# A change to a kernel

A Trainium2 kernel in Tile. Each change is traced through the code before it is run; then its result is given, and at the end why.

## The inputs

From the reference program:

~~~python
D_MODEL = 1024
BATCH = 1
SEQ = 1024
DEPTH = 1
N_NSA_HEADS = 8
N_KV_HEADS = 2
GQA_GROUP = N_NSA_HEADS // N_KV_HEADS
HEAD_DIM = 64
NSA_WIDTH = N_NSA_HEADS * HEAD_DIM
KV_WIDTH = N_KV_HEADS * HEAD_DIM
N_BRANCHES = 3
N_GATES = N_BRANCHES * N_NSA_HEADS
CMP_BLOCK = 32
CMP_STRIDE = 16
CMP_HIDDEN = 4 * HEAD_DIM
SLC_BLOCK = 64
SLC_TOPK = 16
N_LOCAL_BLOCKS = 2
WINDOW = 512
Q_BLOCK = 128
GMLP_WIDTH = D_MODEL - NSA_WIDTH
N_GMLP_GROUPS = 8
GMLP_GROUP_DIM = GMLP_WIDTH // N_GMLP_GROUPS
GMLP_CHUNK = 128
IN_WIDTH = NSA_WIDTH + 6 * KV_WIDTH + N_GATES + 2 * GMLP_WIDTH
D_FF = ((8 * D_MODEL + 3 * 256 - 1) // (3 * 256)) * 256
N_BUCKETS = 32
REL_MAX_DISTANCE = 128
RMS_EPS = 1e-6
LN_EPS = 1e-5
kernel_name = "nsa_gmlp_parallel_hybrid"
gather_blocks = jax.vmap(jax.vmap(lambda blocks, ix: blocks[ix]))
_drawn_inputs = setup_inputs
def setup_inputs(seed: int = 0) -> dict:
    key = jax.random.key(seed)
    ks = jax.random.split(key, 20)
    f32 = jnp.float32
    L = DEPTH
    def nrm(k, shape, scale):
        return jax.random.normal(k, shape, f32) * scale
    def gain(k, shape):
        return 1.0 + 0.05 * jax.random.normal(k, shape, f32)
    return {
        "x": nrm(ks[0], (BATCH, SEQ, D_MODEL), 1.0),
        "rel_bias": nrm(ks[1], (N_BUCKETS, N_NSA_HEADS), 0.5),
        "norm_mix_pre": gain(ks[2], (L, D_MODEL)),
        "norm_mix_post": gain(ks[3], (L, D_MODEL)),
        "norm_ffn_pre": gain(ks[4], (L, D_MODEL)),
        "norm_ffn_post": gain(ks[5], (L, D_MODEL)),
        "w_in": nrm(ks[6], (L, D_MODEL, IN_WIDTH), D_MODEL ** -0.5),
        "cmp_pos_k": nrm(ks[7], (L, CMP_BLOCK, HEAD_DIM), 0.1),
        "cmp_w1_k": nrm(ks[8], (L, CMP_BLOCK * HEAD_DIM, CMP_HIDDEN), (CMP_BLOCK * HEAD_DIM) ** -0.5),
        "cmp_w2_k": nrm(ks[9], (L, CMP_HIDDEN, HEAD_DIM), CMP_HIDDEN ** -0.5),
        "cmp_pos_v": nrm(ks[10], (L, CMP_BLOCK, HEAD_DIM), 0.1),
        "cmp_w1_v": nrm(ks[11], (L, CMP_BLOCK * HEAD_DIM, CMP_HIDDEN), (CMP_BLOCK * HEAD_DIM) ** -0.5),
        "cmp_w2_v": nrm(ks[12], (L, CMP_HIDDEN, HEAD_DIM), CMP_HIDDEN ** -0.5),
        "gmlp_ln_g": gain(ks[13], (L, GMLP_WIDTH)),
        "gmlp_ln_b": nrm(ks[14], (L, GMLP_WIDTH), 0.02),
        "gmlp_w_s": nrm(ks[15], (L, N_GMLP_GROUPS, GMLP_CHUNK, GMLP_CHUNK), GMLP_CHUNK ** -0.5),
        "gmlp_b_s": gain(ks[16], (L, N_GMLP_GROUPS, GMLP_CHUNK)),
        "w_out": nrm(ks[17], (L, D_MODEL, D_MODEL), D_MODEL ** -0.5),
        "w_gate_up": nrm(ks[18], (L, D_MODEL, 2 * D_FF), D_MODEL ** -0.5),
        "w_down": nrm(ks[19], (L, D_FF, D_MODEL), D_FF ** -0.5),
    }
def setup_inputs(seed=0):
    import zlib
    import numpy as np
    out = dict(_drawn_inputs(seed))
    spreads = {}
    factors = {'cmp_pos_k': 8.0, 'gmlp_ln_b': 6.888}
    for name, (base, spread) in spreads.items():
        noise = np.random.default_rng([zlib.crc32(name.encode()), seed]).standard_normal(out[name].shape)
        drawn = base * np.exp(spread * noise) if base else spread * noise
        out[name] = jnp.asarray(drawn.astype(out[name].dtype))
    for name, factor in factors.items():
        out[name] = (out[name] * factor).astype(out[name].dtype)
    return out
~~~

## The kernel

This version passes the check below. Parts that the changes do not touch are left out, as marked.

~~~python
from contextlib import ExitStack
import numpy as np
import concourse.bass as bass
import concourse.tile as tile
from concourse import mybir
from concourse._compat import with_exitstack
F32 = mybir.dt.float32
F32R = mybir.dt.float32r
BF16 = mybir.dt.bfloat16
AF = mybir.ActivationFunctionType
ALU = mybir.AluOpType
PSUM = bass.MemoryType.PSUM
DRAM = bass.MemoryType.DRAM
P = 128
S = 1024
D = 1024
NT = S // P
KD = D // P
H = 8
G = 2
R = 4
DH = 64
NCMP = 63
DFF = 2816
NF = DFF // P
BW = 272
BIG = 1.0e30
BIGI = 1.0e29
RMS_EPS = 1e-6
LN_EPS = 1e-5
C_Q, C_KC, C_VC, C_KS, C_VS, C_KW, C_VW, C_GATE, C_U, C_V = (
    0, 512, 640, 768, 896, 1024, 1152, 1280, 1304, 1816)
A_CHUNKS = {
# ... lines 34 to 60 left out
def trunk_kernel(ctx, tc, x, rel_bias, norm_mix_pre, norm_mix_post, norm_ffn_pre, norm_ffn_post, w_in,
# ... lines 62 to 67 left out
    def pool(name, bufs, side=None, **kw):
        if side is not None:
            kw["side"] = side
        g = tc.tile_pool(name=name, bufs=bufs, reuse_waits="tile", **kw)
        return g, g.__enter__()
    def close(g):
        if isinstance(g, Ring):
            for p, _ in g.stack[::-1]:
                close(p)
        else:
            g.__exit__(None, None, None)
    class Ring:
        def __init__(self, name, n, side=None, **kw):
            self.stack = [pool(f"{name}{i}", 1, side, **kw) for i in range(n)]
            self.pools = list(self.stack)
            self.turn = 0
        def tile(self, shape, dtype, name):
            p = self.pools[self.turn % len(self.pools)][1]
            self.turn += 1
            return p.tile(shape, dtype, name=name)
    const = ctx.enter_context(tc.tile_pool(name="const", bufs=1))
    small = ctx.enter_context(tc.tile_pool(name="small", bufs=4))
    rings = {}
    psp = {}
    dram = ctx.enter_context(tc.tile_pool(name="dram", bufs=1, space=DRAM))
    TAGS = {"a": 3, "t": 3, "p": 1, "w": 1}
    turns = {}
    def turn(key, tags):
        n = turns.get(key, 0)
        turns[key] = n + 1
        return bank(tags[n % len(tags)])
    def bank(tag):
        return psp[tag][1].tile([P, 512], F32, name="ps_" + tag)
    for tag in ("a", "w", "t", "p"):
        psp[tag] = pool("ps_" + tag, TAGS[tag], space=PSUM)
    for tag in ("whi", "wlo"):
        rings[tag] = Ring(tag, 8)
    state = {"dma": 0}
    def dma(out_, in_):
        state["dma"] ^= 1
        nc.sync.dma_start(out=out_, in_=in_)
    ident = const.tile([P, P], F32, name="ident")
    mhalf = const.tile([P, 1], F32, name="mhalf")
    nc.gpsimd.memset(mhalf, -0.5)
    act_warm = const.tile([P, 1], F32, name="act_warm")
    nc.scalar.activation(act_warm, mhalf, AF.Square)
    gates = const.tile([P, NT, 24], F32, name="gates")
    def fl(ap):
        return ap.bitcast(F32)
    def bcast_load(dst, vec, q=nc.scalar):
        n = vec.shape[0]
        src = bass.AP(tensor=vec.tensor, offset=vec.offset, ap=[[0, P], [1, n]])
        q.dma_start(out=dst, in_=src)
    def wload(src, raw=None, leng=None):
        shp = [P] + list(src.shape[1:])
        if raw is None:
            raw = state["raw"].tile([P, 1024], F32, name="raw")
        n = int(np.prod(shp[1:]))
        def view(t):
            v = t[:, :n]
            return v.rearrange("p (a b) -> p a b", b=shp[2]) if len(shp) == 3 else v
        dma(view(raw), src)
        hi = rings["whi"].tile([P, 1024], F32R, name="whi")
        lo = rings["wlo"].tile([P, 1024], F32R, name="wlo")
        nc.gpsimd.tensor_scalar(hi[:, :n], raw[:, :n], 1.0, 1.0, op0=ALU.mult, op1=ALU.mult)
        (leng or nc.vector).tensor_tensor(lo[:, :n], raw[:, :n], fl(hi[:, :n]), op=ALU.subtract)
        return view(hi), view(lo)
    def split(hi, lo, src, heng="act", leng="dve"):
        if heng == "act":
            nc.scalar.copy(hi, src)
        elif heng == "dve":
            nc.vector.tensor_copy(hi, src)
        else:
            nc.gpsimd.tensor_scalar(hi, src, 1.0, 1.0, op0=ALU.mult, op1=ALU.mult)
        e = nc.vector if leng == "dve" else nc.gpsimd
        e.tensor_tensor(lo, src, fl(hi), op=ALU.subtract)
    def rstd_of(ss, n, eps):
        ms = small.tile([P, 1], F32, name="ms")
        nc.vector.tensor_scalar(ms, ss, 1.0 / n, eps, op0=ALU.mult, op1=ALU.add)
        r = small.tile([P, 1], F32, name="rstd")
        nc.gpsimd.tensor_tensor(r, ms, mhalf, op=ALU.pow)
        return r
    def mm3(ps, sh, sl, mh, ml, first, last):
        nc.tensor.matmul(ps, sh, mh, start=first, stop=False)
        nc.tensor.matmul(ps, sh, ml, start=False, stop=False)
        nc.tensor.matmul(ps, sl, mh, start=False, stop=last)
    q_scr = dram.tile([H, DH, S], F32, name="q_scr")
    gm_scr = dram.tile([2, NT, P, 4, P], F32, name="gm_scr")
    h1_scr = dram.tile([NT, P, D], F32, name="h1_scr")
    h2_scr = [dram.tile([P, KD, 512], F32, name=f"h2_scr{half}") for half in range(2)]
    r_scr = dram.tile([H, 400], F32, name="r_scr")
    hid_scr = dram.tile([2, NF, P, 512], F32, name="hid_scr")
    s_scr = dram.tile([H, P, 400], F32, name="s_scr")
    w_in_v = w_in[0].rearrange("(k p) c -> p k c", p=P)
    g_xT, xh, xl = [], [], []
    for half in range(2):
        g_, xTp = pool(f"xTp{half}", 1, "left")
        g_xT.append(g_)
        xh.append(xTp.tile([P, KD, 512], F32R, name=f"xTh{half}"))
        xl.append(xTp.tile([P, KD, 512], F32R, name=f"xTl{half}"))
    def xT(t):
        ts = slice((t % 4) * P, (t % 4 + 1) * P)
        return xh[t // 4][:, :, ts], xl[t // 4][:, :, ts]
    g_raw, state["raw"] = pool("raw", 2, "left")
    g_gm, gmp = pool("gmp", 1, "right")
    BUF4 = 5
    def t4(name, dtype=F32):
        return gmp.tile([P, 1024], dtype, name=name, tag="t4", bufs=BUF4)
    zvh = gmp.tile([P, 4, 512], F32R, name="zvh")
    zvl = gmp.tile([P, 4, 512], F32R, name="zvl")
    gu = gmp.tile([P, 4, 512], F32, name="gu")
    wsh = gmp.tile([P, H, P], F32R, name="wsh")
    wsl = gmp.tile([P, H, P], F32R, name="wsl")
    lng = gmp.tile([P, 512], F32, name="lng")
    lnb = gmp.tile([P, 512], F32, name="lnb")
    bst = const.tile([P, H], F32, name="bst")
    gpre = gmp.tile([P, D], F32, name="gpre")
    def norm_transpose(xt, g_bc, evac, tmp_pool):
        ss = small.tile([P, 1], F32, name="ss")
        xs = tmp_pool()
        nc.scalar.activation(xs, xt, AF.Square, accum_out=ss)
        r = rstd_of(ss, D, RMS_EPS)
        for b in range(2):
            cs = slice(b * 512, (b + 1) * 512)
            nc.vector.scalar_tensor_tensor(xs[:, cs], xt[:, cs], r, g_bc[:, cs], op0=ALU.mult, op1=ALU.mult)
        for b in range(2):
            ps = bank("t")
            for c in range(4):
                nc.tensor.transpose(ps[:, c * P:(c + 1) * P], xs[:, (4 * b + c) * P:(4 * b + c + 1) * P], ident)
            evac(b, ps.rearrange("p (a b) -> p a b", b=P))
    def norm_in(t):
        tok = slice(t * P, (t + 1) * P)
        xt = t4("xt")
        dma(xt, x[tok, :])
        if t == 0:
            bcast_load(gpre, norm_mix_pre[0])
            nc.sync.dma_start(out=ident, in_=eye)
        dh, dl = xT(t)
        norm_transpose(xt, gpre, lambda b, ps: split(dh[:, 4 * b:4 * b + 4, :], dl[:, 4 * b:4 * b + 4, :], ps),
                       lambda: t4("xs"))
    norm_in(0)
    norm_in(1)
    def proj_weights(c0):
        ts = []
        for kk in range(4):
            h_, l_ = wload(w_in_v[:, 2 * kk:2 * kk + 2, c0:c0 + 512])
            ts += [(h_[:, i], l_[:, i]) for i in range(2)]
        return ts
    wv = proj_weights(C_V)
    wu = proj_weights(C_U)
    bcast_load(lng, gmlp_ln_g[0], nc.sync)
    bcast_load(lnb, gmlp_ln_b[0], nc.sync)
    gffn = const.tile([P, KD], F32, name="gffn")
    def prep_spatial():
        gn = const.tile([KD, P], F32, name="gffn_nat")
        nc.scalar.dma_start(out=gn, in_=norm_ffn_pre[0].rearrange("(k p) -> k p", p=P))
        ps = bank("t")
        nc.tensor.transpose(ps[:, :KD], gn, ident[:KD, :KD])
        nc.vector.tensor_copy(gffn, ps[:, :KD])
        wn = t4("ws_nat")
        wn_v = wn.rearrange("p (g s) -> p g s", s=P)
        nc.scalar.dma_start(out=wn_v, in_=gmlp_w_s[0].rearrange("g t s -> t g s"))
        nc.gpsimd.affine_select(out=wn_v, in_=wn_v, pattern=[[0, H], [-1, P]], compare_op=ALU.is_ge,
                                fill=0.0, base=0, channel_multiplier=1)
        for b in range(2):
            ps = bank("t")
            for c in range(4):
                nc.tensor.transpose(ps[:, c * P:(c + 1) * P], wn_v[:, 4 * b + c, :], ident)
            split(wsh[:, 4 * b:4 * b + 4, :], wsl[:, 4 * b:4 * b + 4, :], ps.rearrange("p (a b) -> p a b", b=P))
        bs_nat = const.tile([H, P], F32, name="bs_nat")
        nc.scalar.dma_start(out=bs_nat, in_=gmlp_b_s[0])
        ps = bank("t")
        nc.tensor.transpose(ps[:, :H], bs_nat, ident[:H, :H])
        nc.vector.tensor_copy(bst, ps[:, :H])
    for half in range(2):
        for n in range(4):
            t = half * 4 + n
            tok = slice(t * P, (t + 1) * P)
            if t + 2 < NT:
                norm_in(t + 2)
            ps = bank("a")
            for k in range(KD):
                mm3(ps, xT(t)[0][:, k, :], xT(t)[1][:, k, :], wv[k][0], wv[k][1], k == 0, k == KD - 1)
            tmp = t4("gv")
            gv, cv = tmp[:, :512], tmp[:, 512:]
            s1 = small.tile([P, 1], F32, name="s1")
            nc.scalar.activation(gv, ps, AF.Gelu_apprx_tanh, accum_out=s1)
            mean = small.tile([P, 1], F32, name="mean")
            nc.vector.tensor_scalar(mean, s1, 1.0 / 512, None, op0=ALU.mult)
            nc.vector.tensor_scalar(cv, gv, mean, None, op0=ALU.subtract)
            s2 = small.tile([P, 1], F32, name="s2")
            nc.scalar.activation(gv, cv, AF.Square, accum_out=s2)
            r = rstd_of(s2, 512, LN_EPS)
            nc.vector.scalar_tensor_tensor(gv, cv, r, lng, op0=ALU.mult, op1=ALU.mult)
            nc.gpsimd.tensor_tensor(gv, gv, lnb, op=ALU.add)
            split(zvh[:, n, :], zvl[:, n, :], gv)
            ps = bank("w")
            for k in range(KD):
                mm3(ps, xT(t)[0][:, k, :], xT(t)[1][:, k, :], wu[k][0], wu[k][1], k == 0, k == KD - 1)
            nc.scalar.activation(gu[:, n, :], ps, AF.Gelu_apprx_tanh)
        if half == 0:
            prep_spatial()
        for g in range(8):
            cs = slice(g * 64, (g + 1) * 64)
            ps = bank("a")
            mm3(ps[:, :256], wsh[:, g, :], wsl[:, g, :], zvh[:, :, cs], zvl[:, :, cs], True, True)
            nc.vector.scalar_tensor_tensor(gu[:, :, cs], ps[:, :256].rearrange("p (n d) -> p n d", d=64),
                                           bst[:, g:g + 1], gu[:, :, cs], op0=ALU.add, op1=ALU.mult)
        for n in range(4):
            t = half * 4 + n
            ps = bank("t")
            for c in range(4):
                nc.tensor.transpose(ps[:, c * P:(c + 1) * P], gu[:, n, c * P:(c + 1) * P], ident)
            gmt = t4("gmt", F32R)
            split(gmt[:, :512], gmt[:, 512:], ps)
            for hl in range(2):
                nc.sync.dma_start(out=gm_scr[hl, t], in_=fl(gmt[:, hl * 512:(hl + 1) * 512]).rearrange(
                    "p (a b) -> p a b", b=P))
    close(g_gm)
    g_u, up_ = pool("U", 1, "left")
    U = up_.tile([P, G, S], F32, name="U")
    g_k, kp = pool("kp", 1, "right")
    KL = 64 + 2 * S
    kt_ = [kp.tile([P, KL], F32R, name=f"kt{g}") for g in range(G)]
    vch = kp.tile([64, G, P], F32R, name="vch")
    g_cm, cmpool = pool("cmp", 1, "right")
    bh = cmpool.tile([P, 16, G, 64], F32R, name="bh")
    bl = cmpool.tile([P, 16, G, 64], F32R, name="bl")
    def proj_t(c0, evac):
        h_, l_ = wload(w_in_v[:, :, c0:c0 + P])
        for hf in range(2):
            ps = turn("proj", "aaaw")
            ts = slice(hf * 512, (hf + 1) * 512)
            for k in range(KD):
                mm3(ps, h_[:, k, :], l_[:, k, :], xh[hf][:, k, :], xl[hf][:, k, :], k == 0, k == KD - 1)
            evac(ps, hf)
    def evac_u(ps, hf):
        for g in range(G):
            src = ps[64 * g:64 * g + 64, :]
            nc.scalar.copy(U[0:64, g, hf * 512:(hf + 1) * 512], src)
            if hf == 0:
                nc.vector.tensor_copy(U[64:128, g, 0:511], src[:, 1:512])
            else:
                nc.vector.tensor_copy(U[64:128, g, 511:1023], src)
    def evac_k(base):
        def f(ps, hf):
            for g in range(G):
                src = ps[64 * g:64 * g + 64, :]
                cs = slice(base + hf * 512, base + (hf + 1) * 512)
                nc.scalar.copy(kt_[g][0:64, cs], src)
                nc.vector.tensor_tensor(kt_[g][64:128, cs], src, fl(kt_[g][0:64, cs]), op=ALU.subtract)
        return f
    def compress(w1, w2, pos, which):
        pn = cmpool.tile([16, P], F32, name="pos_nat", bufs=2)
        nc.scalar.dma_start(out=pn, in_=pos[0].rearrange("(kt jj) d -> kt (jj d)", jj=2))
        ps = bank("t")
        nc.tensor.transpose(ps[:, :16], pn, ident[:16, :16])
        posT = cmpool.tile([P, 16], F32, name="posT", bufs=2)
# ... lines 326 to 335 left out
        ps = bank("p")
# ... lines 337 to 342 left out
        hid = cmpool.tile([P, 256], F32, name="chid", bufs=1)
        nc.scalar.activation(hid, ps[:, :256], AF.Gelu_apprx_tanh)
        ps = bank("t")
        for c in range(2):
            nc.tensor.transpose(ps[:, c * P:(c + 1) * P], hid[:, c * P:(c + 1) * P], ident)
        hT = cmpool.tile([P, 2, 2, P], F32R, name="chidT", bufs=1)
        split(hT[:, 0], hT[:, 1], ps[:, :256].rearrange("p (a b) -> p a b", b=P))
        w2r = cmpool.tile([P, 2, DH], F32, name="w2r", bufs=1)
        nc.scalar.dma_start(out=w2r, in_=w2[0].rearrange("(k p) d -> p k d", p=P))
        w2s = cmpool.tile([P, 2, 2, DH], F32R, name="w2s", bufs=1)
        split(w2s[:, 0], w2s[:, 1], w2r)
        ps = bank("p")
# ... lines 355 to 376 left out
    vt = vp.tile([P, NT, 2, G, P], F32R, name="vt")
    B = vp.tile([P, H, BW], F32, name="B")
    C = vp.tile([P, H, P], F32, name="C")
    MW = vp.tile([P, P], F32, name="MW")
    nc.scalar.dma_start(out=MW, in_=window_edge)
    g_bp, bp = pool("bp", 1, "right")
    tab = bp.tile([32, H], F32, name="tab")
    nc.scalar.dma_start(out=tab, in_=rel_bias)
    esb = bp.tile([32, 400], F32, name="esb")
    nc.scalar.dma_start(out=esb, in_=bucket_sel)
    mrow = bp.tile([H, 400], F32, name="mrow")
    nc.scalar.dma_start(out=mrow, in_=causal_row)
    ps = bank("p")
# ... lines 390 to 401 left out
    def evac_q(m):
        def f(ps, hf):
            qs = qp.tile([P, 512], F32, name="qs")
            nc.scalar.mul(qs, ps, -0.125)
            nc.sync.dma_start(out=q_scr[2 * m:2 * m + 2, :, hf * 512:(hf + 1) * 512].rearrange("h d t -> (h d) t"),
                              in_=qs)
        return f
# ... lines 409 to 411 left out
    for k0, k1 in ((0, 3), (3, 6), (6, 8)):
        n = (k1 - k0) * 280
        raw = state["raw"].tile([P, 1024], F32, name="raw")
        whi = rings["whi"].tile([P, 1024], F32R, name="whi")
        wlo = rings["wlo"].tile([P, 1024], F32R, name="wlo")
# ... lines 417 to 423 left out
        ps = turn("vproj", "wpt")
        for k in range(KD):
            mm3(ps[:, :280], xT(t)[0][:, k, :], xT(t)[1][:, k, :], vw[k][0], vw[k][1], k == 0, k == KD - 1)
        src = ps[:, :256].rearrange("p (a d) -> p a d", d=DH)
        dst = vt[:, t].rearrange("p b g c -> p (b g) c")
# ... lines 429 to 437 left out
    for g_ in reversed(g_xT):
        close(g_)
    g_at = []
    at = {}
# ... lines 442 to 447 left out
        g_, at[nm] = pool("at_" + nm, 1, "left")
        g_at.append(g_)
    bc = {}
    def load_bc():
        bc["post"] = at["late"].tile([P, D], F32, name="gpost")
        bcast_load(bc["post"], norm_mix_post[0])
    def load_q(i, g, pr):
        qr = at["q"].tile([P, 2, P], F32, name="qr", bufs=2)
        h0 = g * R + 2 * pr
        for dup in range(2):
            nc.sync.dma_start(out=qr[64 * dup:64 * dup + 64],
                              in_=q_scr[h0:h0 + 2, :, i * P:(i + 1) * P].rearrange("h d t -> d h t"))
        qt = at["q"].tile([P, 2, 2, P], F32R, name="qt", bufs=4)
        split(qt[:, 0], qt[:, 1], qr, "pool", "pool")
        return qt
    TILES = [7, 6, 5, 4, 3, 2, 1, 0]
# ... lines 464 to 469 left out
    def load_wo(n):
        for k in range(len(wo), min(KD, len(wo) + n)):
            raw = at["late"].tile([P, D], F32, name="wo_raw", tag="xt" if k % 2 else "h1", bufs=1)
            wo.append(wload(w_out_v[:, k, :], raw, WOE))
    wout_args = {}
    HP = 100
    OPJ = (1, 0)
    WO0, WO1, WON, WOE = 1, 5, 2, nc.gpsimd
    PRE = (1, 1)
    def output_proj(i):
# ... lines 480 to 482 left out
        gmh = at["late"].tile([P, 2, 4, P], F32R, name="gmh", bufs=1)
        for hl in range(2):
            nc.gpsimd.dma_start(out=gmh[:, hl], in_=gm_scr[hl, i])
        xt = at["late"].tile([P, D], F32, name="xt", tag="xt", bufs=1)
        nc.sync.dma_start(out=xt, in_=x[i * P:(i + 1) * P, :])
        s2 = small.tile([P, 2], F32, name="s2o")
        h1 = at["late"].tile([P, D], F32, name="h1", tag="h1", bufs=1)
        for nh in range(2):
# ... lines 491 to 498 left out
        ss = small.tile([P, 1], F32, name="ss")
        nc.vector.tensor_tensor(ss, s2[:, 0:1], s2[:, 1:2], op=ALU.add)
        r = rstd_of(ss, D, RMS_EPS)
        for nh in range(2):
            cs = slice(nh * 512, (nh + 1) * 512)
            nc.vector.scalar_tensor_tensor(h1[:, cs], h1[:, cs], r, bc["post"][:, cs], op0=ALU.mult, op1=ALU.mult)
# ... lines 505 to 507 left out
    def pre_ffn(i, h1, xt):
        ss = small.tile([P, 1], F32, name="ss")
        nc.scalar.activation(xt, h1, AF.Square, accum_out=ss)
        r = rstd_of(ss, D, RMS_EPS)
        nc.scalar.activation(xt, h1, AF.Copy, scale=r)
        for b in range(2):
# ... lines 514 to 516 left out
            tl = at["late"].tile([P, 4, P], F32, name="h2s", bufs=2)
# ... lines 518 to 520 left out
    for ti, i in enumerate(TILES):
# ... lines 522 to 524 left out
        mixh = at["mix"].tile([P, 4, P], F32R, name="mixh", bufs=2)
        mixl = at["mix"].tile([P, 4, P], F32R, name="mixl", bufs=2)
        for g in range(G):
            for pr in range(2):
# ... lines 529 to 539 left out
                sums = small.tile([P, 2, 3], F32, name="sums")
                with tc.high_priority(HP):
                    for hh in range(2):
                        r = pr * 2 + hh
                        h = g * R + r
                        L = at["L"].tile([P, 64 + S + 640], F32, "L")
                        pts.append(L)
                        mm = small.tile([P, 8], F32, name="mm", bufs=6)
                        def logits(c0, c1):
                            ps = bank("a")
                            w = max(256, c1 - c0)
                            nc.tensor.matmul(ps[:, :w], qt[:, 0, hh, :], kt_[g][:, c0:c0 + w], start=True, stop=False)
                            nc.tensor.matmul(ps[:, :w], qt[:, 1, hh, :], kt_[g][:, c0:c0 + w], start=False, stop=True)
                            return ps
                        def biased(dst, src, b, init, col):
                            nc.vector.tensor_tensor_reduce(dst, src, b, scale=1.0, scalar=init, op0=ALU.add, op1=ALU.min,
                                                           accum_out=mm[:, col:col + 1])
                        def plain(dst, src, init, col):
                            nc.vector.tensor_scalar(dst, src, 1.0, init, op0=ALU.mult, op1=ALU.min,
                                                    accum_out=mm[:, col:col + 1])
# ... lines 560 to 597 left out
                wts = small.tile([P, 2, 3], F32, name="wts")
# ... lines 599 to 611 left out
                for gi, grp in enumerate(groups):
# ... lines 613 to 619 left out
                    ph = at["pt"].tile([P, 512], F32R, name="ph", bufs=3)
                    pl = at["pt"].tile([P, 512], F32R, name="pl", bufs=3)
# ... lines 622 to 627 left out
                tmp = at["o"].tile([64, 256], F32, name="otmp", bufs=1)
                nc.scalar.copy(tmp, pv[64:128, :256])
                os_ = at["o"].tile([P, P], F32, name="os", bufs=1)
                for hh in range(2):
                    nc.vector.tensor_tensor(os_[64 * hh:64 * hh + 64, :], pv[0:64, hh * P:(hh + 1) * P],
                                            tmp[:, hh * P:(hh + 1) * P], op=ALU.add)
                split(mixh[:, g * 2 + pr, :], mixl[:, g * 2 + pr, :], os_)
        wout_args[i] = (mixh, mixl)
    pre_ffn(TILES[-1], *output_proj(TILES[-1]))
    for g_ in reversed(g_at):
        close(g_)
    close(g_v)
    close(g_k)
    close(rings["wlo"])
    close(rings["whi"])
    fbanks = None
    def acc_bank():
        if fbanks is None:
            return turn("plain", "awap")
        return fbanks.tile([P, 512], F32, name="fb")
    HK = KD // 2
    PF_T1, PF_T2, PF_T3, PF_T4 = 2, 2, 2, 2
    g_b = []
    bps = {}
    for tag in ("r1t4", "b22", "b12t3", "t1", "t2", "b11", "b21"):
        g_, bps[tag] = pool("ffn_" + tag, 1, "right")
        g_b.append(g_)
    def btile(tag, dtype=F32R):
        return bps[tag].tile([P, 2, HK, 512], dtype, name="b_" + tag, tag=tag)
    opp = Ring("ffn_ops", 12, "left")
    g_rw, rwp = pool("ffn_raw", 3, "left")
    g_sl, slp = pool("ffn_sil", 5, "left")
    g_x0, x0p = pool("ffn_x0", 1, "left")
    def bsplit(dst, src, k, pool_from=HK):
        split(dst[:, 0, k], dst[:, 1, k], src, "act", "dve" if k < pool_from else "pool")
    def h2_load(dst, half):
        for a in range(2):
            for kq in range(2):
                k = a * HK + 2 * kq
                nc.sync.dma_start(out=dst[:, a, 2 * kq:2 * kq + 2], in_=h2_scr[half][:, k:k + 2, :])
    raw1 = btile("r1t4", F32)
    h2_load(raw1, 1)
    b12 = btile("b12t3")
    b22 = btile("b22")
    wgu = w_gate_up[0].rearrange("(k p) c -> p k c", p=P)
    def load_w(r, m, fp, a):
        c0 = m * DFF + fp * 256
        nc.sync.dma_start(out=r, in_=wgu[:, a * HK:(a + 1) * HK, c0:c0 + 256])
    def load_pair(m, fp):
        rs = []
        for a in range(2):
            rs.append(rwp.tile([P, HK, 256], F32, name="wraw"))
            load_w(rs[a], m, fp, a)
        return rs
    def operand(src, o=None, heng="act", leng="dve"):
        if o is None:
            o = opp.tile([P, 2, HK, P], F32R, name="op")
        split(o[:, 0], o[:, 1], src, heng, leng)
        return o
    def product(ps, a, b):
        for k in range(HK):
            mm3(ps, a[:, 0, k], a[:, 1, k], b[:, 0, k], b[:, 1, k], k == 0, k == HK - 1)
    def hid_out(f, half, sil):
        nc.sync.dma_start(out=hid_scr[half, f], in_=sil)
    praw = bps["b11"].tile([P, 2, 2, HK, 256], F32, name="plain_raw", tag="b11")
    pop = bps["t1"].tile([P, 4, 2, HK, P], F32R, name="plain_op", tag="t1")
    plain = {}
    for m in range(2):
        for a in range(2):
            load_w(praw[:, m, a], m, 0, a)
    for j in range(2):
        for m in range(2):
            plain[m, j] = [operand(praw[:, m, a, :, j * P:(j + 1) * P], pop[:, 2 * m + a] if j == 0 else None)
                           for a in range(2)]
    for a, dst in enumerate((b12, b22)):
        for k in range(HK):
            bsplit(dst, raw1[:, a, k], k)
    def plain_pass(half, blo, bhi):
        for j in range(2):
            sil = slp.tile([P, 512], F32, name="sil")
            for m in range(2):
                ps = acc_bank()
                for k in range(KD):
                    a, b = plain[m, j][k // HK], (blo, bhi)[k // HK]
                    kk = k % HK
                    mm3(ps, a[:, 0, kk], a[:, 1, kk], b[:, 0, kk], b[:, 1, kk], k == 0, k == KD - 1)
                if m == 0:
                    nc.scalar.activation(sil, ps, AF.Silu)
                else:
                    nc.vector.tensor_tensor(sil, ps, sil, op=ALU.mult)
            hid_out(j, half, sil)
    plain_pass(1, b12, b22)
    for tag in ("p", "t", "w", "a"):
        close(psp[tag][0])
    fbanks = Ring("fb", 8, space=PSUM)
    raw0 = x0p.tile([P, 2, HK, 512], F32, name="raw0")
    h2_load(raw0, 0)
    b11 = btile("b11")
    b21 = btile("b21")
    for a, dst in enumerate((b11, b21)):
        for k in range(HK):
            bsplit(dst, raw0[:, a, k], k)
    plain_pass(0, b11, b21)
    def sub_all(dst, x_, y_):
        for k in range(HK):
            nc.vector.tensor_tensor(dst[:, k], x_[:, k], y_[:, k], op=ALU.subtract)
    sub_all(raw0[:, 0], raw1[:, 0], raw0[:, 0])
    sub_all(raw1[:, 0], raw1[:, 1], raw1[:, 0])
    sub_all(raw1[:, 1], raw1[:, 1], raw0[:, 0])
    t2 = btile("t2")
    for k in range(HK):
        bsplit(t2, raw1[:, 1, k], k, PF_T2)
    t1 = btile("t1")
    for k in range(HK):
        bsplit(t1, raw0[:, 0, k], k, PF_T1)
    t3 = btile("b12t3")
    for k in range(HK):
        bsplit(t3, raw1[:, 0, k], k, PF_T3)
    sub_all(raw0[:, 1], raw0[:, 1], raw1[:, 1])
    t4_ = btile("r1t4")
    for k in range(HK):
        bsplit(t4_, raw0[:, 1, k], k, PF_T4)
    close(g_x0)
    g_s, sp_ = pool("ffn_s", 4, "left")
    g_c, cp_ = pool("ffn_c", 7, "left")
    def prep_pair(m, fp):
        lo, hi = load_pair(m, fp)
        a11, a21 = lo[:, :, :P], lo[:, :, P:]
        a12, a22 = hi[:, :, :P], hi[:, :, P:]
        def comb(x_, y_, op):
            s_ = sp_.tile([P, HK, P], F32, name="s")
            nc.vector.tensor_tensor(s_, x_, y_, op=op)
            return s_
        o = {1: operand(a11)}
        s1 = comb(a21, a22, ALU.add)
        s2 = comb(s1, a11, ALU.subtract)
        o[6] = operand(s2)
        s3 = comb(a11, a21, ALU.subtract)
        o[7] = operand(s3)
        o[5] = operand(s1)
        o[2] = operand(a12)
        s4 = comb(a12, s2, ALU.subtract)
        o[3] = operand(s4)
        o[4] = operand(a22)
        return o
    sils = {}
    def run_pair(m, fp, o):
        f0 = 2 * fp
        def cc():
            return cp_.tile([P, 512], F32, name="cc")
        def add(dst, ps, y_):
            nc.vector.tensor_tensor(dst, ps, y_, op=ALU.add)
        def bank_of(j, b):
            ps = acc_bank()
            product(ps, o[j], b)
            return ps
        p = bank_of(1, b11)
        c1, u2 = cc(), cc()
        nc.scalar.copy(c1, p)
        p = bank_of(6, t2)
        add(u2, p, c1)
        p7 = bank_of(7, t3)
        u3 = cc()
        add(u3, p7, u2)
        p5 = bank_of(5, t1)
        c22 = cc()
        add(c22, p5, u3)
        add(u2, p5, u2)
        done(m, f0 + 1, 1, c22)
        p = bank_of(2, b21)
        add(c1, p, c1)
        done(m, f0, 0, c1)
        p = bank_of(3, b22)
        add(u2, p, u2)
        done(m, f0, 1, u2)
        p = bank_of(4, t4_)
        add(u3, p, u3)
        done(m, f0 + 1, 0, u3)
    def done(m, f, half, src):
        if m == 0:
            sils[f, half] = slp.tile([P, 512], F32, name="sil")
            nc.scalar.activation(sils[f, half], src, AF.Silu)
        else:
            sil = sils.pop((f, half))
            nc.vector.tensor_tensor(sil, src, sil, op=ALU.mult)
            hid_out(f, half, sil)
    units = [(m, fp) for fp in range(1, NF // 2) for m in range(2)]
    ops_ = prep_pair(*units[0])
    for n, u in enumerate(units):
        nxt = prep_pair(*units[n + 1]) if n + 1 < len(units) else None
        run_pair(*u, ops_)
        ops_ = nxt
    for g_ in [g_c, g_s, g_sl, g_rw]:
        close(g_)
    close(opp)
    for g_ in g_b[::-1]:
        close(g_)
    RES = 3
    g_wd = [pool(f"wd_raw{a}", 1, "left") for a in range(NF)]
    wd_slot = [0, 1, 2, 3, 4, 12, 13, 14, 18, 5, 6, 7, 8, 9, 10, 11, 15, 16, 17, 19, 20, 21]
    g_h1, h1p = pool("f2_h1", 5, "left")
    g_d, dp_ = pool("f2_ops", 1, "left")
    g_h, hp_ = pool("f2_y", 1, "right")
    wdr = [None] * NF
    def load_f2(half, f):
        if half == 0:
            wdr[f] = g_wd[wd_slot[f]][1].tile([P, D], F32, name="wdr")
            nc.sync.dma_start(out=wdr[f], in_=w_down[0][f * P:(f + 1) * P, :])
        hr = dp_.tile([P, 512], F32, name="hidr", bufs=3)
        nc.sync.dma_start(out=hr, in_=hid_scr[half, f])
        ho = dp_.tile([P, 2, 512], F32R, name="hido", bufs=5)
        split(ho[:, 0], ho[:, 1], hr)
        wo_ = dp_.tile([P, 2, D], F32R, name="wdo", bufs=4)
        split(wo_[:, 0], wo_[:, 1], wdr[f], "pool", "dve")
        return ho, wo_
    def f2_mm(ps, o, t, nh, first, last):
        ho, wo_ = o
        ts = slice(t * P, (t + 1) * P)
        cs = slice(nh * 512, (nh + 1) * 512)
        mm3(ps, ho[:, 0, ts], ho[:, 1, ts], wo_[:, 0, cs], wo_[:, 1, cs], first, last)
    def finish(tg, accs, h1r, gfp):
        sq = small.tile([P, 2], F32, name="sqf")
        y = hp_.tile([P, D], F32, name="y", bufs=3)
        for nh in range(2):
            cs = slice(nh * 512, (nh + 1) * 512)
            jk = hp_.tile([P, 512], BF16, name="jk", bufs=2)
            nc.scalar.activation(jk, accs[nh], AF.Square, accum_out=sq[:, nh:nh + 1])
            nc.vector.tensor_tensor(y[:, cs], accs[nh], gfp[:, cs], op=ALU.mult)
        ss = small.tile([P, 1], F32, name="ss")
        nc.vector.tensor_tensor(ss, sq[:, 0:1], sq[:, 1:2], op=ALU.add)
        r = rstd_of(ss, D, RMS_EPS)
        for nh in range(2):
            cs = slice(nh * 512, (nh + 1) * 512)
            nc.vector.scalar_tensor_tensor(y[:, cs], y[:, cs], r, h1r[:, cs], op0=ALU.mult, op1=ALU.add)
            (nc.sync if nh == 0 else nc.scalar).dma_start(out=out[tg * P:(tg + 1) * P, cs], in_=y[:, cs])
    for half in range(2):
        accs = [[acc_bank() for _ in range(2)] for _ in range(4)]
        os2 = [load_f2(half, f) for f in range(2)]
        for f in range(NF - RES):
            o = os2.pop(0)
            os2.append(load_f2(half, f + 2))
            for t in range(4):
                for nh in range(2):
                    f2_mm(accs[t][nh], o, t, nh, f == 0, False)
        os2.append(load_f2(half, NF - 1))
        h1r = []
        if half == 0:
            gfp = hp_.tile([P, D], F32, name="gfp")
            bcast_load(gfp, norm_ffn_post[0])
        for t in range(4):
            h1r.append(h1p.tile([P, D], F32, name="h1r"))
            nc.sync.dma_start(out=h1r[t], in_=h1_scr[half * 4 + t])
        for t in range(4):
            for nh in range(2):
                for j in range(RES):
                    f2_mm(accs[t][nh], os2[j], t, nh, False, j == RES - 1)
            finish(half * 4 + t, accs[t], h1r[t], gfp)
    for g_ in [g_h, g_d, g_h1] + [g_ for g_, _ in g_wd[::-1]]:
        close(g_)
    close(fbanks)
_INS = ["x", "rel_bias", "norm_mix_pre", "norm_mix_post", "norm_ffn_pre", "norm_ffn_post", "w_in",
        "cmp_pos_k", "cmp_w1_k", "cmp_w2_k", "cmp_pos_v", "cmp_w1_v", "cmp_w2_v",
        "gmlp_ln_g", "gmlp_ln_b", "gmlp_w_s", "gmlp_b_s", "w_out", "w_gate_up", "w_down"]
def kernel(**inputs):
    import concourse.bacc as _bacc
    import concourse.tile as _tile
    from concourse.bass_utils import run_bass_kernel_spmd as _run
    nc = _bacc.Bacc("TRN2", target_bir_lowering=False, num_devices=1)
    arrays, args = {}, []
    feeds = [(n, np.ascontiguousarray(inputs[n])) for n in _INS] + list(shape_constants().items())
    for name, a in feeds:
        arrays[f"in_{name}_dram"] = a
        args.append(nc.dram_tensor(f"in_{name}_dram", a.shape, mybir.dt.from_np(a.dtype), kind="ExternalInput").ap())
    args.append(nc.dram_tensor("out_0_dram", (1, S, D), F32, kind="ExternalOutput").ap())
    with _tile.TileContext(nc, schedule_with_timeline_sim=True) as tc:
        trunk_kernel(tc, *args)
    r = _run(nc, [arrays], core_ids=[0])
    return r.results[0]["out_0_dram"]
~~~

## The check

Each version is built for the chip and then run in the instruction-level simulator with its race detector on. The run must end, and the outputs must be finite and agree with the reference within bounds. A version can fail by a data race, a semaphore race, a deadlock, NaN or inf, wrong values, a read of memory that it has not written, or a refusal by the build. The simulator fills memory that was never written with NaN and refuses most reads of bytes that still belong to an earlier tile. Tile gives a tile its slot at its first write; tiles of one tag take their slots in the order in which the code first writes them, while other ready work may be reordered; a deadlock over slots is found when the kernel is built. The race detector takes semaphore waits and drains, with what follows from them, as order. Queue order serves between TensorE's matmuls and transposes, except in the row-tile case below; on another engine it does not order a compute instruction's write after an earlier compute instruction's read, whatever the distance. It also counts as data races, when nothing orders them, two engines on one PSUM bank and 32-partition quadrant, reads included; two matmuls from different row tiles of one tiling mode into one bank and quadrant; and two Pool instructions in which different Q7 cores both read or both write the same 16 partitions, the cores being counted from each operand's start partition. A wait on an engine's compute instruction covers its earlier compute instructions. Most reads of SBUF or PSUM bytes last written under another tensor's name are refused, padding included.

## Change 1, to the kernel above

~~~diff
--- before.py
+++ after.py
@@ -156,7 +156,7 @@
     h1_scr = dram.tile([NT, P, D], F32, name="h1_scr")
     h2_scr = [dram.tile([P, KD, 512], F32, name=f"h2_scr{half}") for half in range(2)]
     r_scr = dram.tile([H, 400], F32, name="r_scr")
-    hid_scr = dram.tile([2, NF, P, 512], F32, name="hid_scr")
+    hid_scr = dram.tile([7, NF // 2, P, 512], F32, name="hid_scr")
     s_scr = dram.tile([H, P, 400], F32, name="s_scr")
     w_in_v = w_in[0].rearrange("(k p) c -> p k c", p=P)
     g_xT, xh, xl = [], [], []
@@ -687,8 +687,28 @@
     def product(ps, a, b):
         for k in range(HK):
             mm3(ps, a[:, 0, k], a[:, 1, k], b[:, 0, k], b[:, 1, k], k == 0, k == HK - 1)
-    def hid_out(f, half, sil):
-        nc.sync.dma_start(out=hid_scr[half, f], in_=sil)
+    hids = {}
+    def hid_out(j, fp, src):
+        nc.sync.dma_start(out=hid_scr[j - 1, fp], in_=src)
+    def hid_done(f, half, sil):
+        fp, k = f // 2, f % 2
+        hids[fp, half, k] = sil
+        if (half, k) != (1, 0):
+            hid_out({(0, 0): 1, (0, 1): 2, (1, 1): 4}[half, k], fp, sil)
+    def hid_sums(fp, part):
+        a11, a12, a21, a22 = (hids.get((fp, half, k)) for half in range(2) for k in range(2))
+        def comb(x_, y_, op, dst=None):
+            if dst is None:
+                dst = cc()
+            nc.gpsimd.tensor_tensor(dst, x_, y_, op=op)
+            return dst
+        if part == 0:
+            hid_out(7, fp, comb(a11, a21, ALU.subtract))
+            hid_out(5, fp, comb(a21, a22, ALU.add, a21))
+            hids[fp] = comb(a21, a11, ALU.subtract)
+            hid_out(6, fp, hids[fp])
+        else:
+            hid_out(3, fp, comb(a12, hids[fp], ALU.subtract))
     praw = bps["b11"].tile([P, 2, 2, HK, 256], F32, name="plain_raw", tag="b11")
     pop = bps["t1"].tile([P, 4, 2, HK, P], F32R, name="plain_op", tag="t1")
     plain = {}
@@ -715,7 +735,7 @@
                     nc.scalar.activation(sil, ps, AF.Silu)
                 else:
                     nc.vector.tensor_tensor(sil, ps, sil, op=ALU.mult)
-            hid_out(j, half, sil)
+            hid_done(j, half, sil)
     plain_pass(1, b12, b22)
     for tag in ("p", "t", "w", "a"):
         close(psp[tag][0])
@@ -750,6 +770,10 @@
     close(g_x0)
     g_s, sp_ = pool("ffn_s", 4, "left")
     g_c, cp_ = pool("ffn_c", 7, "left")
+    def cc():
+        return cp_.tile([P, 512], F32, name="cc")
+    hid_sums(0, 0)
+    hid_sums(0, 1)
     def prep_pair(m, fp):
         lo, hi = load_pair(m, fp)
         a11, a21 = lo[:, :, :P], lo[:, :, P:]
@@ -773,8 +797,6 @@
     sils = {}
     def run_pair(m, fp, o):
         f0 = 2 * fp
-        def cc():
-            return cp_.tile([P, 512], F32, name="cc")
         def add(dst, ps, y_):
             nc.vector.tensor_tensor(dst, ps, y_, op=ALU.add)
         def bank_of(j, b):
@@ -800,9 +822,13 @@
         p = bank_of(3, b22)
         add(u2, p, u2)
         done(m, f0, 1, u2)
+        if m == 1:
+            hid_sums(fp, 0)
         p = bank_of(4, t4_)
         add(u3, p, u3)
         done(m, f0 + 1, 0, u3)
+        if m == 1:
+            hid_sums(fp, 1)
     def done(m, f, half, src):
         if m == 0:
             sils[f, half] = slp.tile([P, 512], F32, name="sil")
@@ -810,7 +836,7 @@
         else:
             sil = sils.pop((f, half))
             nc.vector.tensor_tensor(sil, src, sil, op=ALU.mult)
-            hid_out(f, half, sil)
+            hid_done(f, half, sil)
     units = [(m, fp) for fp in range(1, NF // 2) for m in range(2)]
     ops_ = prep_pair(*units[0])
     for n, u in enumerate(units):
@@ -822,67 +848,139 @@
     close(opp)
     for g_ in g_b[::-1]:
         close(g_)
-    RES = 3
-    g_wd = [pool(f"wd_raw{a}", 1, "left") for a in range(NF)]
-    wd_slot = [0, 1, 2, 3, 4, 12, 13, 14, 18, 5, 6, 7, 8, 9, 10, 11, 15, 16, 17, 19, 20, 21]
-    g_h1, h1p = pool("f2_h1", 5, "left")
+    NP = NF // 2
+    ROUNDS = ((1, 2), (6, 5), (7, 4), (3,))
+    RES = (2, 2, 2, 5)
+    g_wd = [pool(f"wd_raw{a}", 1, "left") for a in range(2 * NF)]
+    wd_slot = [0, 1, 2, 3, 4, 5, 6, 7, 8, 9, 24, 25, 26, 27, 28, 29, 36, 37, 10, 11, 12, 13, 14, 15, 16, 17, 18, 19, 20, 21, 22, 23, 30, 31, 32, 33, 34, 35, 38, 39, 40, 41, 42, 43]
+    g_h1, h1p = pool("f2_h1", 4, "left")
     g_d, dp_ = pool("f2_ops", 1, "left")
-    g_h, hp_ = pool("f2_y", 1, "right")
-    wdr = [None] * NF
-    def load_f2(half, f):
-        if half == 0:
-            wdr[f] = g_wd[wd_slot[f]][1].tile([P, D], F32, name="wdr")
-            nc.sync.dma_start(out=wdr[f], in_=w_down[0][f * P:(f + 1) * P, :])
-        hr = dp_.tile([P, 512], F32, name="hidr", bufs=3)
-        nc.sync.dma_start(out=hr, in_=hid_scr[half, f])
-        ho = dp_.tile([P, 2, 512], F32R, name="hido", bufs=5)
-        split(ho[:, 0], ho[:, 1], hr)
-        wo_ = dp_.tile([P, 2, D], F32R, name="wdo", bufs=4)
-        split(wo_[:, 0], wo_[:, 1], wdr[f], "pool", "dve")
-        return ho, wo_
-    def f2_mm(ps, o, t, nh, first, last):
-        ho, wo_ = o
+    g_g, gp_ = pool("f2_g", 1, "right")
+    g_y, yp = pool("f2_y", 16, "right")
+    wdr = {}
+    def wd_load(f, ch):
+        wdr[f, ch] = g_wd[wd_slot[len(wdr)]][1].tile([P, 512], F32, name="wdr")
+        nc.sync.dma_start(out=wdr[f, ch], in_=w_down[0][f * P:(f + 1) * P, ch * 512:(ch + 1) * 512])
+    def down_operands(r, fp):
+        if r < 2:
+            for k in range(2):
+                wd_load(2 * fp + k, r)
+        def comb(x_, y_, op, dst=None):
+            if dst is None:
+                dst = dp_.tile([P, 512], F32, name="tt", bufs=3)
+            nc.vector.tensor_tensor(dst, x_, y_, op=op)
+            return dst
+        b11, b21 = wdr[2 * fp, 0], wdr[2 * fp + 1, 0]
+        if r == 0:
+            srcs = (b11, b21)
+        else:
+            b12, b22 = wdr[2 * fp, 1], wdr[2 * fp + 1, 1]
+            if r == 1:
+                t1 = comb(b12, b11, ALU.subtract)
+                srcs = (comb(b22, t1, ALU.subtract), t1)
+            elif r == 2:
+                t3 = comb(b22, b12, ALU.subtract)
+                t4 = comb(t3, b11, ALU.add)
+                srcs = (t3, comb(b21, t4, ALU.subtract, t4))
+            else:
+                srcs = (b22,)
+        o = []
+        for j, src in zip(ROUNDS[r], srcs):
+            hr = dp_.tile([P, 512], F32, name="hidr", bufs=4)
+            nc.sync.dma_start(out=hr, in_=hid_scr[j - 1, fp])
+            ho = dp_.tile([P, 2, 512], F32R, name="hido", bufs=6)
+            split(ho[:, 0], ho[:, 1], hr)
+            bo = dp_.tile([P, 2, 512], F32R, name="wdo", bufs=6)
+            split(bo[:, 0], bo[:, 1], src, "pool", "dve")
+            o.append((ho, bo))
+        return o
+    def down_mm(ps, o, t, first, last):
+        ho, bo = o
         ts = slice(t * P, (t + 1) * P)
-        cs = slice(nh * 512, (nh + 1) * 512)
-        mm3(ps, ho[:, 0, ts], ho[:, 1, ts], wo_[:, 0, cs], wo_[:, 1, cs], first, last)
-    def finish(tg, accs, h1r, gfp):
-        sq = small.tile([P, 2], F32, name="sqf")
-        y = hp_.tile([P, D], F32, name="y", bufs=3)
-        for nh in range(2):
-            cs = slice(nh * 512, (nh + 1) * 512)
-            jk = hp_.tile([P, 512], BF16, name="jk", bufs=2)
-            nc.scalar.activation(jk, accs[nh], AF.Square, accum_out=sq[:, nh:nh + 1])
-            nc.vector.tensor_tensor(y[:, cs], accs[nh], gfp[:, cs], op=ALU.mult)
+        mm3(ps, ho[:, 0, ts], ho[:, 1, ts], bo[:, 0], bo[:, 1], first, last)
+    def yt():
+        return yp.tile([P, 512], F32, name="yt")
+    def add(dst, ps, y_):
+        nc.vector.tensor_tensor(dst, ps, y_, op=ALU.add)
+    sqs = {}
+    def post(tg, ch, y_):
+        if tg not in sqs:
+            sqs[tg] = small.tile([P, 2], F32, name="sqf")
+        jk = gp_.tile([P, 512], BF16, name="jk", bufs=2)
+        nc.scalar.activation(jk, y_, AF.Square, accum_out=sqs[tg][:, ch:ch + 1])
+        nc.gpsimd.tensor_tensor(y_, y_, gfp[:, ch * 512:(ch + 1) * 512], op=ALU.mult)
+    def finish(tg, ys, h1r):
+        sq = sqs.pop(tg)
         ss = small.tile([P, 1], F32, name="ss")
         nc.vector.tensor_tensor(ss, sq[:, 0:1], sq[:, 1:2], op=ALU.add)
         r = rstd_of(ss, D, RMS_EPS)
-        for nh in range(2):
-            cs = slice(nh * 512, (nh + 1) * 512)
-            nc.vector.scalar_tensor_tensor(y[:, cs], y[:, cs], r, h1r[:, cs], op0=ALU.mult, op1=ALU.add)
-            (nc.sync if nh == 0 else nc.scalar).dma_start(out=out[tg * P:(tg + 1) * P, cs], in_=y[:, cs])
-    for half in range(2):
-        accs = [[acc_bank() for _ in range(2)] for _ in range(4)]
-        os2 = [load_f2(half, f) for f in range(2)]
-        for f in range(NF - RES):
-            o = os2.pop(0)
-            os2.append(load_f2(half, f + 2))
+        for ch in range(2):
+            cs = slice(ch * 512, (ch + 1) * 512)
+            nc.vector.scalar_tensor_tensor(ys[ch], ys[ch], r, h1r[:, cs], op0=ALU.mult, op1=ALU.add)
+            (nc.sync if ch == 0 else nc.scalar).dma_start(out=out[tg * P:(tg + 1) * P, cs], in_=ys[ch])
+    c1, c11, u2, vv, c22 = ([None] * 4 for _ in range(5))
+    def evac(r, t, ps):
+        if r == 0:
+            c1[t], c11[t] = yt(), yt()
+            nc.scalar.copy(c1[t], ps[0])
+            add(c11[t], ps[1], c1[t])
+        elif r == 1:
+            u2[t], vv[t] = c1[t], yt()
+            add(u2[t], ps[0], u2[t])
+            add(vv[t], ps[1], u2[t])
+        elif r == 2:
+            c22[t] = yt()
+            add(c22[t], ps[0], vv[t])
+            add(u2[t], ps[0], u2[t])
+            add(u2[t], ps[1], u2[t])
+            post(4 + t, 1, c22[t])
+            post(4 + t, 0, u2[t])
+            finish(4 + t, (u2[t], c22[t]), h1r[4 + t])
+        else:
+            add(vv[t], ps[0], vv[t])
+            post(t, 1, vv[t])
+            finish(t, (c11[t], vv[t]), h1r[t])
+    h1r = {}
+    def load_h1(tg):
+        h1r[tg] = h1p.tile([P, D], F32, name="h1r")
+        nc.sync.dma_start(out=h1r[tg], in_=h1_scr[tg])
+    steps = [(r, fp) for r in range(4) for fp in range(NP)]
+    ops_ = {}
+    AHEAD = 2
+    def fetch(n):
+        if n < len(steps) and n not in ops_:
+            ops_[n] = down_operands(*steps[n])
+    for n in range(AHEAD):
+        fetch(n)
+    for r, prods in enumerate(ROUNDS):
+        acc = [[acc_bank() for _ in prods] for t in range(4)]
+        if r == 1:
+            gfp = gp_.tile([P, D], F32, name="gfp")
+            bcast_load(gfp, norm_ffn_post[0], nc.sync)
+        if r >= 2:
             for t in range(4):
-                for nh in range(2):
-                    f2_mm(accs[t][nh], o, t, nh, f == 0, False)
-        os2.append(load_f2(half, NF - 1))
-        h1r = []
-        if half == 0:
-            gfp = hp_.tile([P, D], F32, name="gfp")
-            bcast_load(gfp, norm_ffn_post[0])
+                load_h1(4 * (3 - r) + t)
+        if r == 2:
+            for t in range(4):
+                post(t, 0, c11[t])
+        main = NP - RES[r]
+        for fp in range(main):
+            n = r * NP + fp
+            fetch(n + AHEAD)
+            for t in range(4):
+                for j in range(len(prods)):
+                    down_mm(acc[t][j], ops_[n][j], t, fp == 0, False)
+            del ops_[n]
+        for fp in range(main, NP):
+            fetch(r * NP + fp)
+        for k in range(AHEAD):
+            fetch((r + 1) * NP + k)
         for t in range(4):
-            h1r.append(h1p.tile([P, D], F32, name="h1r"))
-            nc.sync.dma_start(out=h1r[t], in_=h1_scr[half * 4 + t])
-        for t in range(4):
-            for nh in range(2):
-                for j in range(RES):
-                    f2_mm(accs[t][nh], os2[j], t, nh, False, j == RES - 1)
-            finish(half * 4 + t, accs[t], h1r[t], gfp)
-    for g_ in [g_h, g_d, g_h1] + [g_ for g_, _ in g_wd[::-1]]:
+            for j in range(len(prods)):
+                for fp in range(main, NP):
+                    down_mm(acc[t][j], ops_[r * NP + fp][j], t, False, fp == NP - 1)
+            evac(r, t, acc[t])
+    for g_ in [g_y, g_g, g_d, g_h1] + [g_ for g_, _ in g_wd[::-1]]:
         close(g_)
     close(fbanks)
 _INS = ["x", "rel_bias", "norm_mix_pre", "norm_mix_post", "norm_ffn_pre", "norm_ffn_post", "w_in",
~~~

### Trace

1. Hunks in order.
- `hid_scr`: `[2, NF, P, 512]` becomes `[7, NF // 2, P, 512]`, in DRAM.
- `hid_out`, `hid_done`, `hid_sums`: new writers of `hid_scr[j - 1, fp]`. Sums run on GpSimd, into `cc` tiles or in place on `sil`.
- `plain_pass` and `done`: call `hid_done`.
- `cc` moves out of `run_pair`; `hid_sums(0, ..)` runs after pool `ffn_c` opens; `run_pair` calls `hid_sums` when `m == 1`.
- Down projection: four rounds of seven products. 44 one-slot `wd_raw` pools of [P, 512], `f2_h1` with 4, `f2_ops` (tt 3, hidr 4, hido 6, wdo 6), `f2_g` (gfp, jk 2), `f2_y` with 16. PSUM ring `fb` of 8. `sqf` tiles come from `small`, kept in the dict `sqs`.

2. Hidden sums. Is every plane of `hid_scr` written, and with what? `hid_done` sends (0,0) to 1, (0,1) to 2, (1,1) to 4. `hid_sums` part 0 sends a11-a21 to 7, then writes a21+a22 in place on a21 and sends it to 5. It then makes `hids[fp] = a21 - a11` from the new a21, so S2, and sends that to 6. Part 1 sends a12-S2 to 3. Plane a21 is held back by `(half, k) != (1, 0)`, so the in-place add spoils nothing that is stored. In `run_pair` at `m == 1`, `done` has been called for (f0+1,1), (f0,0) and (f0,1) before part 0, and for (f0+1,0) before part 1. `hids.get` returns None for a12 in part 0, unused there. fp 0 comes from `plain_pass`, fp 1..10 from `units`: all 7 x 11 planes are written.

3. Slots of `sil` (5) and `cc` (7). The plain pass holds four `sil` tiles until `hid_sums(0, 0)` and, for a12, `hid_sums(0, 1)`; the fifth goes to the first `done` at `m == 0`, and the next needs one of the four, whose readers stand earlier in the code. For `cc`, an `m == 1` pass writes c1, u2, u3, c22, then the 7-sum, S2 and S4: seven, several finished by then. No earlier tile waits on a later one. GpSimd sees only SBUF operands there.

4. Algebra. Round 1: `t1 = b12 - b11`, T2 = b22 - t1, paired with (6, 5). Round 2: t3 = b22 - b12, t4 = t3 + b11 = T2, then `comb(b21, t4, ALU.subtract, t4)` = b21 - T2 = -T4, paired with (7, 4). Evacuation: c11 = P1+P2; u2 = P1+P6; vv = u2+P5; c22 = vv+P7; u2 += P7, then the negated P4 is added; vv += P3. These are the four Winograd blocks: c11 (rows 0, ch 0), vv (rows 0, ch 1), u2 (rows 1, ch 0), c22 (rows 1, ch 1). The calls `post(4 + t, 1, c22[t])` and `post(t, 1, vv[t])` match.

5. Space, in bytes per partition. 44 x 2048 = 90112; h1r 4 x 4096 = 16384; f2_ops 6144 + 8192 + 24576 + 24576 = 63488; gfp and jk 4096 + 2048 = 6144; yt 32768. Sum 208896. The FFN phase of the earlier version, with the same `const` and `small`, held 12 x 4096 + 7 x 16384 + 3 x 4096 + 5 x 2048 + 4 x 2048 + 7 x 2048 = 208896. That built, so the same total fits.

6. Operand slots at round seams. With RES 2 the end of round 0 holds steps 9 and 10, four `hido`, and fetches steps 11 and 12, four more, with six slots. Does step 12 block the remaining matmuls? Those read only `ops_[9]` and `ops_[10]`, which are filled; their completion frees the slots. The waiting splits are not inputs to them. In the main loop three steps of two make six. `yt` is written 4 + 4 + 4 + 4 = 16 times with 16 slots.

7. PSUM. Rounds 0, 1, 2 take eight banks each, round 3 takes turns 24..27, banks 0..3. Those held round 2's t = 0, 1, whose readers are the Vector `add` calls, not `post`. Round 3's matmuls are therefore not held by `post`.

8. `sqf`. The pool is `small = ctx.enter_context(tc.tile_pool(name="small", bufs=4))`, and `sqs[tg] = small.tile([P, 2], F32, name="sqf")` gives no other count, so there are four slots. At the start of round 2, `post(t, 0, c11[t])` for t = 0..3 first-writes sqf(0), sqf(1), sqf(2), sqf(3): all four are taken. Each stays in use until `nc.vector.tensor_tensor(ss, sq[:, 0:1], sq[:, 1:2], op=ALU.add)` in `finish(t, ...)`, which for t = 0..3 is called only from round 3's `evac`.
At the end of round 2, `evac(2, 0, ..)` calls `post(4, 1, c22[0])`, whose activation is the first write of sqf(4), a fifth tile. Is a slot free? None: sqf(0) still has to receive its column 1 from `post(0, 1, vv[0])` in round 3 and then be read. The `pop` in `finish` drops only a dict entry.

9. Can reordering save it, with round 3 run ahead of `post(4, 1, ..)`? By step 7 the matmuls and the `add` into vv[0] could go first. But `post(0, 1, vv[0])` writes a `jk` tile: `jk = gp_.tile([P, 512], BF16, name="jk", bufs=2)`. Numbered in code order, jk 1..4 belong to the c11 posts, jk 5 to `post(4, 1, ..)`, up to jk 12 for `post(7, 0, ..)`, and jk 13 to `post(0, 1, ..)`. Tiles of one tag are first written in code order, so jk 13 comes after jk 5. The instruction that writes jk 5 is the very activation that waits for sqf(4).
The cycle: activation of `post(4, 1)` waits for a `sqf` slot; sqf(0) is freed only after `post(0, 1)` and its `ss` add; `post(0, 1)` waits behind jk 5. For sqf(1), sqf(2), sqf(3) the same chain holds with jk 14, 15, 16. The `ss` tag gives the same order again: `finish(4)` writes its `ss` before `finish(0)` does.

10. A second knot on the same path: `load_h1(0)` in round 3 needs one of four `h1r` slots, held by h1r[4..7] until `finish(4..7)`, which need sqf(4..7). Alone it would resolve, since those finishes stand earlier; with step 9 it stays blocked too.

11. Remaining places. `gfp` is loaded in round 1, before the first `post`. `wdr` for both column halves is loaded in rounds 0 and 1, before rounds 2 and 3 read it. `wd_slot` is a list of 44 for `len(wdr)` 0..43. `fetch` is guarded by `n < len(steps)`. None of these fails.

12. Weighing. The algebra, storage and space close. The shortage of `sqf` slots does not depend on timing: four tiles are held across the seam from round 2 to round 3, while eight more activations of round 2 must come before the ones that free them. It is met while the build assigns slots, before any run could show a race or a value. The forecast is a deadlock over slots reported at the build.

Verdict before the run: it deadlocks (chance of passing: 3 in 100).

### Result

The version deadlocked.

~~~text
DeadlockException: Deadlock detected!
Tile h1r_12503 (needed by I-12504, InstDMACopy from kernel.py::946) is waiting for a slot of tag 'h1r' (without tag= or offset=, a tile's tag is its name) of pool 'f2_h1' (bufs=4); all of that tag's slots are held by h1r_11922, h1r_11924, h1r_11926, h1r_11928.
Tile sqf_12383 (needed by I-12385, InstActivation from kernel.py::910) is waiting for a slot of tag 'sqf' (without tag= or offset=, a tile's tag is its name) of pool 'small' (bufs=4); all of that tag's slots are held by sqf_11930, sqf_11934, sqf_11938, sqf_11942.
If the tiles on a line above must be live at the same time, raise bufs= for their tag or give some of them another tag.
  line 1000, in kernel: with _tile.TileContext(nc, schedule_with_timeline_sim=True) as tc:
~~~

## Trying a fix

Steps 8 and 9 found it: `sqf_12383`, needed by I-12385, is the fifth `sqf`; the four holders, `sqf_11930` to `sqf_11942`, are the c11 posts' tiles. `h1r_12503` is step 10's consequence. Rows 4 to 7 need their own slots; the idle `s2o` tag has four.

~~~diff
--- before.py
+++ after.py
@@ -906,5 +906,5 @@
     def post(tg, ch, y_):
         if tg not in sqs:
-            sqs[tg] = small.tile([P, 2], F32, name="sqf")
+            sqs[tg] = small.tile([P, 2], F32, name="sqf", tag="sqf" if tg < 4 else "s2o")
         jk = gp_.tile([P, 512], BF16, name="jk", bufs=2)
         nc.scalar.activation(jk, y_, AF.Square, accum_out=sqs[tg][:, ch:ch + 1])
~~~

Tiles 0 to 3 keep `sqf`; tiles 4 to 7 take the four `s2o` slots, whose output-projection readers stand far earlier. `finish(4)` to `finish(7)` can then run and free `h1r` for round 3. Both tags hold [P, 2] F32, so the space total does not grow. The remaining risk is what the deadlock hid: an unseen race, or rounding of the seven-product sums beyond the bounds. These weigh less than the closed cycle. Chance of passing: 85 in 100.

The patched version passed the check.

The run confirms that four more slots end the deadlock and that the sums agree within bounds; the patched version was not run on a chip. The patch cures the fault: all eight accumulators have slots, with no space added and no part of the change undone. It ties the second four to the `s2o` tag of `output_proj`. Raising `bufs` on the `sqf` line would be another place. Rows 4 to 7 need a slot that rows 0 to 3 do not hold, but not four: `evac` calls `finish` for each of them before the next row's `post`, so by the code one slot more, `bufs=5`, would be enough; that was not run.

## Why change 1 failed

The deciding rule is the stated Tile slot rule: a tile takes its slot at its first write, and tiles of one tag are first written in code order. The pool's `bufs=4` sets the count. Before the change, `finish` wrote and read its `sqf` within one call, so each tile was released before a later one needed its slot.

On a chip. The build stops while the instructions are being ordered, so no program exists and nothing reaches a chip.

The trace in hindsight. Right cause. Steps 8 and 9 decided it: the count across the seam and the closed escape by reordering both recount correctly. Step 10's claim that the `h1r` knot alone would resolve is borne out, since the patched version keeps four `h1r` slots. Step 5's 208896 bytes recounts on both sides, and the passing run bears out the algebra and storage of steps 2 and 4. One slip in step 2 decides nothing: "`hids.get` returns None for a12 in part 0" is true of fp 1 to 10, but for fp 0 `plain_pass` has already stored a12.

To carry over. When a loop is reordered so that a per-row statistic is begun in one round and finished in a later one, count the most such tiles that must be live at once, those held across the seam together with those first written in between and not yet released, against the `bufs` of their tag. Then check whether another tag's first-write order stops the releasing instructions from moving ahead.
